# A change to a kernel

A Trainium2 kernel in Tile. Each change is traced through the code before it is run; then its result is given, and at the end why.

## The inputs

From the reference program:

~~~python
D_MODEL = 1024
BATCH = 1
SEQ = 256
DEPTH = 4
DEC_BATCH = 1
DEC_SEQ = 64
PAST_LEN = 256
CHUNK = 64
N_MIXERS = 3
N_RET = (DEPTH + 2) // 3
N_POOL = (DEPTH + 1) // 3
N_ATT = DEPTH // 3
D_FF = 2816
EPS = 1e-6
RET_HEADS = 4
RET_DK = D_MODEL // RET_HEADS
RET_DV = 2 * D_MODEL // RET_HEADS
ROPE_BASE = 10000.0
POOL_WINDOWS = (2, 4, 8, 16)
POOL_GROUPS = 4
POOL_GC = D_MODEL // POOL_GROUPS
POOL_BUF = 15
ATT_HEADS = 16
ATT_HD = D_MODEL // ATT_HEADS
LEFT_CHUNKS = 8
BAND_ROWS = LEFT_CHUNKS * CHUNK
REL_MIN = -(CHUNK - 1)
REL_MAX = 256
REL_SIZE = REL_MAX - REL_MIN + 1
NEG_INF = -1e30
kernel_name = 'hybrid_streaming_encoder_step'
F32 = jnp.float32
_drawn_inputs = setup_inputs
def setup_inputs(seed: int = 0) -> dict:
    key = jax.random.key(seed)
    ks = jax.random.split(key, 26)
    def nrm(k, shape, scale):
        return jax.random.normal(k, shape, F32) * scale
    wc = min(BAND_ROWS, PAST_LEN)
    d = D_MODEL
    return {
        'x_prompt': nrm(ks[0], (BATCH, SEQ, d), 1.0),
        'x_sample': nrm(ks[1], (DEC_BATCH, DEC_SEQ, d), 1.0),
        'c_prompt': nrm(ks[2], (BATCH, d), 1.0),
        'c_sample': nrm(ks[3], (DEC_BATCH, d), 1.0),
        'state_ret': nrm(ks[4], (N_RET, DEC_BATCH, RET_HEADS, RET_DK, RET_DV), 0.5),
        'state_pool': nrm(ks[5], (N_POOL, DEC_BATCH, POOL_BUF, d), 1.0),
        'cache_att_k': nrm(ks[6], (N_ATT, DEC_BATCH, wc, ATT_HEADS, ATT_HD), 1.0),
        'cache_att_v': nrm(ks[7], (N_ATT, DEC_BATCH, wc, ATT_HEADS, ATT_HD), 1.0),
        'norm_g': 1.0 + nrm(ks[8], (DEPTH, 3, d), 0.02),
        'ada_w': nrm(ks[9], (DEPTH, d, 9 * d), 0.5 * d ** -0.5),
        'ada_b': nrm(ks[10], (DEPTH, 9 * d), 0.02),
        'ffn1_w_in': nrm(ks[11], (DEPTH, d, 2 * D_FF), d ** -0.5),
        'ffn1_w_out': nrm(ks[12], (DEPTH, D_FF, d), D_FF ** -0.5),
        'ffn2_w_in': nrm(ks[13], (DEPTH, d, 2 * D_FF), d ** -0.5),
        'ffn2_w_out': nrm(ks[14], (DEPTH, D_FF, d), D_FF ** -0.5),
        'ret_w_in': nrm(ks[15], (N_RET, d, 6 * d), d ** -0.5),
        'ret_w_out': nrm(ks[16], (N_RET, 2 * d, d), (2 * d) ** -0.5),
        'ret_gn_g': 1.0 + nrm(ks[17], (N_RET, RET_HEADS, RET_DV), 0.02),
        'pool_w': nrm(ks[18], (N_POOL, POOL_GROUPS, POOL_GC, POOL_GC), POOL_GC ** -0.5),
        'pool_b': nrm(ks[19], (N_POOL, d), 0.02),
        'pool_scale': 1.0 + nrm(ks[20], (N_POOL, d), 0.02),
        'att_w_qkv': nrm(ks[21], (N_ATT, d, 3 * d), d ** -0.5),
        'att_w_o': nrm(ks[22], (N_ATT, d, d), d ** -0.5),
        'att_q_g': 1.0 + nrm(ks[23], (N_ATT, ATT_HD), 0.02),
        'att_k_g': 1.0 + nrm(ks[24], (N_ATT, ATT_HD), 0.02),
        'att_rel_bias': nrm(ks[25], (N_ATT, ATT_HEADS, REL_SIZE), 0.5),
    }
def setup_inputs(seed=0):
    import zlib
    import numpy as np
    out = dict(_drawn_inputs(seed))
    spreads = {}
    factors = {'cache_att_k': 2.8, 'ret_gn_g': 8.0, 'pool_b': 4.746, 'pool_scale': 8.0, 'att_q_g': 8.0}
    for name, (base, spread) in spreads.items():
        noise = np.random.default_rng([zlib.crc32(name.encode()), seed]).standard_normal(out[name].shape)
        drawn = base * np.exp(spread * noise) if base else spread * noise
        out[name] = __import__('jax').numpy.asarray(drawn.astype(out[name].dtype))
    for name, factor in factors.items():
        out[name] = (out[name] * factor).astype(out[name].dtype)
    return out
~~~

## The kernel

This version passes the check below. Parts that the changes do not touch are left out, as marked.

~~~python
import heapq
from collections import deque
from contextlib import ExitStack
import numpy as np
import concourse.bass as bass
import concourse.tile as tile
from concourse import mybir
from concourse._compat import with_exitstack
F32 = mybir.dt.float32
F32R = mybir.dt.float32r
I32 = mybir.dt.int32
AF = mybir.ActivationFunctionType
ALU = mybir.AluOpType
AX = mybir.AxisListType
PSUM = bass.MemoryType.PSUM
P = 128
D = 1024
KT = D // P
NP_, NS = 256, 64
NT = NP_ + NS
SEQS = ((0, NP_), (NP_, NT))
TOKT = ((0, 128), (128, 256), (256, 320))
NB = NT + 2
# ... lines 24 to 26 left out
FT = DFF // P
EPS = 1e-6
RH, RDK, RDV = 4, 256, 512
WINDOWS = (2, 4, 8, 16)
NBUF = 15
NPAIR = 8
HD = 64
REL_MIN, REL_MAX = -63, 256
NEG = -1e30
GAMMA = [1.0 - 2.0 ** (-5.0 - h) for h in range(RH)]
# ... lines 37 to 46 stand in the diff
def sub_tiles(kind, layer):
    j = layer // 3
    out = []
    if kind in ("ffn1", "ffn2"):
        wi, wo = kind + "_w_in", kind + "_w_out"
        for m in range(FT):
            for kt in range(KT):
                out.append((wi, layer, kt, m * P))
                out.append((wi, layer, kt, DFF + m * P))
        for m in range(KT):
            for kt in range(FT):
                out.append((wo, layer, kt, m * P))
    elif kind == "ret":
        for h in range(RH):
            for base, n, w in ((0, 2, RDK), (D, 2, RDK), (2 * D, 4, RDV), (4 * D, 4, RDV)):
# ... lines 62 to 68 stand in the diff
                for m in range(2):
                    out.append(("pool_w", (j, g), kt, m * P))
    else:
        for hp, part in att_columns():
# ... lines 73 to 89 stand in the diff
        starts.append(n)
        n += len(sub_tiles(kind, layer)) // 8
    return starts, n
def ada_plan(subs):
    starts, total = chunk_starts(subs)
    due, room = {}, [0.0] * total
    for n, (kind, layer) in enumerate(subs):
        w_in = {"ffn1": 44, "ffn2": 44, "ret": 48, "att": 24, "pool": 0}[kind]
        due[3 * n + 2] = starts[n] + w_in
        if n + 1 < len(subs):
# ... lines 100 to 102 left out
        for c in range(size):
            if 3 <= c < size - 2:
                room[starts[n] + c] = (ROOM_IN if c < w_in else ROOM_OUT)[kind[:3]]
# ... lines 106 to 117 left out
    at = 1.0
    for i, v in enumerate(on_pe):
        rest = min((due[u] - 2 - at) / (KT / PE_STEP * (k + 1)) for k, u in enumerate(on_pe[i:]))
        for kt in range(0, KT, PE_STEP):
            plan.setdefault(int(at), []).append(("a", v, kt))
            at += max(0.0, rest)
    return plan
def ada_layout(subs):
    return {v: what for todo in ada_plan(subs).values() for what, v, _ in todo} | {0: "a", 1: "a"}
class Consts:
    def __init__(self):
        self.at, self.parts, self.n = {}, [], 0
    def add(self, name, a):
        a = np.asarray(a, np.float32).reshape(P, -1)
        self.at[name] = (self.n, self.n + a.shape[1])
        self.parts.append(a)
        self.n += a.shape[1]
def constants():
# ... lines 136 to 142 left out
    own = (np.arange(P) >= NP_ - NPOOL + P) & (np.arange(P) < NT - NPOOL + P)
# ... lines 144 to 146 left out
def tables():
    c = Consts()
    half = RDK // 2
    inv = np.float32(10000.0) ** (-np.arange(half, dtype=np.float32) / np.float32(half))
    ang = np.arange(NT, dtype=np.float32)[None, :] * inv.astype(np.float32)[:, None]
# ... lines 152 to 161 left out
    c.add("qdec", np.broadcast_to(g ** (np.arange(NS) + 1.0)[None, None, :], (P, RH, NS)))
    return c
def windows():
    out = np.zeros((P, 4, 448))
    for g, w in enumerate(WINDOWS):
# ... lines 167 to 171 left out
        for i in range(NS):
# ... lines 173 to 176 left out
            out[first + NT + 1, g, c] = min(i + 1, w) / w - 1.0
    return out.astype(np.float32)
CONSTS, TABLES = constants(), tables()
class Stream:
    def __init__(self, k, subs):
        self.k, self.nc = k, k.nc
        self.plan = ada_plan(subs)
        _, self.total = chunk_starts(subs)
        self.units = [("a", 1, kt) for kt in range(KT)]
        self.units += [("a", 0, kt) for kt in range(6)] + [("m", 0)] + [("a", 0, kt) for kt in range(6, 8)]
        self.units += [("m", c) for c in range(1, min(AHEAD, self.total))]
        for n in range(self.total):
            todo = self.plan.get(n, [])
            if n + AHEAD < self.total:
                self.units.append(("m", n + AHEAD))
            self.units += [("a", v, i + kt) for what, v, i in todo if what == "a" for kt in range(PE_STEP)]
# ... lines 193 to 196 left out
        self.chunk, self.pos = -1, 8
        for _ in range(NRAW):
            self.load()
    def load(self):
        if self.next_load >= len(self.units):
            return
        u = self.units[self.next_load]
        self.next_load += 1
        t = self.k.raw.tile([P, 1024], F32, tag="raw", name="raw")
        src = self.k.wmain[u[1]] if u[0] == "m" else self.k.wada[u[1], u[2]]
        self.nc.sync.dma_start(out=t, in_=src)
        self.loaded.append((u, t))
# ... lines 209 to 218 left out
    def split_lo(self, c):
        if c < self.total:
            hi, t = self.split_t[c]
            lo = self.k.split.tile([P, 1024], F32R, tag="lo", name="lo")
            self.nc.vector.tensor_tensor(out=lo, in0=t, in1=hi.bitcast(F32), op=ALU.subtract)
            self.load()
            self.split_t[c][1] = lo
    def next_tile(self):
        return self.next_tiles(1)
    def next_tiles(self, n):
        if self.pos == 8:
            self.split_t.pop(self.chunk, None)
            self.chunk += 1
            self.pos = 0
            self.split_hi(self.chunk + AHEAD)
            self.k.tick()
            for what, v, i in self.plan.get(self.chunk, []):
# ... lines 236 to 243 stand in the diff
        hi, lo = self.split_t[self.chunk]
        s = slice(self.pos * P, (self.pos + n) * P)
        self.pos += n
        return hi[:, s], lo[:, s]
class Kernel:
    def __init__(self, ctx, tc, a, subs):
        self.tc, self.nc, self.a = tc, tc.nc, a
        self.subs = subs
# ... lines 252 to 258 stand in the diff
        self.mod = ctx.enter_context(tc.tile_pool(name="mod", bufs=4))
        self.small = ctx.enter_context(tc.tile_pool(name="small", bufs=2))
        self.twin = ctx.enter_context(tc.tile_pool(name="twin", bufs=NTWIN))
        self.wide = ctx.enter_context(tc.tile_pool(name="wide", bufs=NWIDE))
        self.mm = ctx.enter_context(tc.tile_pool(name="mm", bufs=2, space=PSUM))
        self.wk = ctx.enter_context(tc.tile_pool(name="wk", bufs=3, space=PSUM))
        self.adap = ctx.enter_context(tc.tile_pool(name="adap", bufs=1, space=PSUM))
        def load(name, shape):
            t = one.tile(shape, F32, tag=name, name=name)
            self.nc.sync.dma_start(out=t, in_=a[name])
# ... lines 269 to 274 stand in the diff
        cst = load("cst", [P, CONSTS.n])
# ... lines 276 to 281 stand in the diff
                lo, hi = TABLES.at[name]
                ap = tab[:, lo:hi]
                return ap.rearrange("p (a b) -> p a b", b=dims[1]) if dims else ap
            self.cos, self.sin = const("cos"), const("sin")
# ... lines 286 to 292 stand in the diff
        self.rx = one.tile([P, NPOOL], F32, tag="rx", name="rx")
        self.acc = one.tile([P, 384], F32, tag="acc", name="acc")
        self.cpad = one.tile([P, KT, 32], F32, tag="cpad", name="cpad")
        nc.vector.memset(self.rx, 1.0)
        nc.vector.memset(self.acc, 0.0)
        nc.vector.memset(self.cpad, 0.0)
        self.modv = {}
        self.ada_ps = None
    def mm3(self, out, hi, lo, xh, xl, start, stop):
        t = self.nc.tensor
        t.matmul(out=out, lhsT=hi, rhs=xh, start=start, stop=False)
# ... lines 304 to 318 stand in the diff
        return self.wide.tile([P, NT], F32, tag="wide", name=name)
    def parts(self, src):
        t = self.twins("part", F32R)
        hi, lo = t[:, 0, 0:NT], t[:, 1, 0:NT]
        self.nc.scalar.activation(out=hi, in_=src, func=AF.Copy)
        self.nc.vector.tensor_tensor(out=lo, in0=src, in1=hi.bitcast(F32), op=ALU.subtract)
        return hi, lo
    def parts_later(self, src, done):
        t = self.twins("part", F32R)
        hi, lo = t[:, 0, 0:NT], t[:, 1, 0:NT]
# ... lines 329 to 332 left out
        self.at(1, rest)
# ... lines 334 to 346 left out
    def at(self, delay, f):
        self.queued += 1
        heapq.heappush(self.queue, (self.now + delay, self.queued, f))
    def after_norm(self, delay, f):
        self.at(max(delay, self.rx_at - self.now), f)
    def tick(self):
        self.now += 1
        while self.queue and self.queue[0][0] <= self.now:
# ... lines 355 to 358 left out
    def ada_pe(self, v, kts):
        nc = self.nc
        for kt in kts:
            if kt == 0:
                self.ada_ps = self.adap.tile([P, 256], F32, tag="ada", name="ada")
            t = self.stream.take(("a", v, kt))
# ... lines 365 to 367 left out
            self.stream.load()
        if kts[-1] == KT - 1:
            tr = self.small.tile([P, KT, 32], F32, tag="adat", name="adat", bufs=1)
# ... lines 371 to 373 left out
    def ada_dve(self, v, i):
# ... lines 375 to 377 left out
        t = self.stream.take(("d", v, i))
        for s in range(2):
            nc.vector.scalar_tensor_tensor(out=self.junk, in0=t, scalar=1.0, in1=self.cb[:, s], op0=ALU.mult,
                                           op1=ALU.mult, accum_out=self.modv[v][:, i, s:s + 1])
        self.stream.load()
        if i == KT - 1:
            self.ada_end(v, self.modv[v], self.modv[v])
    def ada_end(self, v, o, src):
# ... lines 386 to 389 left out
        kind = self.subs[n][0]
# ... lines 391 to 396 left out
    def operand_hi(self, n, t):
        g = self.modv[3 * n + 1]
        for s, (b, e) in enumerate(SEQS):
            self.nc.scalar.activation(out=self.xh[:, t, b:e], in_=self.x[:, t, b:e], func=AF.Copy,
                                      scale=g[:, t, s:s + 1])
    def operand_lo(self, n, t):
        g = self.modv[3 * n + 1]
        for s, (b, e) in enumerate(SEQS):
# ... lines 405 to 407 left out
    def square(self, t):
        sq = self.acc if t == 0 else self.single("sq")
        self.nc.scalar.activation(out=sq[:, 0:NT], in_=self.x[:, t, :], func=AF.Square)
        return sq
    def add_square(self, t, sq):
        if t:
            self.nc.vector.tensor_tensor(out=self.acc[:, 0:NT], in0=self.acc[:, 0:NT], in1=sq[:, 0:NT], op=ALU.add)
    def shift_columns(self, n):
        nc = self.nc
        b = self.modv[3 * n]
        nc.scalar.activation(out=self.xh[:, :, NT:NB], in_=b, func=AF.Copy)
        nc.vector.tensor_tensor(out=self.xl[:, :, NT:NB], in0=b, in1=self.xh[:, :, NT:NB].bitcast(F32), op=ALU.subtract)
    def rstd(self, cols):
        ps = self.wk.tile([P, 512], F32, tag="wk", name="stat")
        for k, (b, e) in enumerate(cols):
            self.nc.tensor.matmul(out=ps[:, k:k + 1], lhsT=self.acc[:, b:e], rhs=self.ones, start=True, stop=True)
        m = self.small.tile([P, 3], F32, tag="m3", name="m3")
        self.nc.vector.tensor_scalar(out=m, in0=ps[:, 0:3], scalar1=1.0 / D, scalar2=EPS, op0=ALU.mult, op1=ALU.add)
        return self.rsqrt(m, 3)
    def begin(self):
        nc = self.nc
        st = {}
        def stat():
            st["y"] = self.rstd(tuple((P * k, P * k + P) for k in range(3)))
        def spread():
            y = st["y"]
            ps = self.wk.tile([P, 512], F32, tag="wk", name="rps")
            for k, (b, e) in enumerate(TOKT):
# ... lines 436 to 444 stand in the diff
        g = self.modv[3 * n + 2] if gain is None else gain
        for s, (b, e) in enumerate(SEQS):
            nc.vector.scalar_tensor_tensor(out=self.x[:, m, b:e], in0=ps[:, b:e], scalar=g[:, m, s:s + 1],
                                           in1=self.x[:, m, b:e], op0=ALU.mult, op1=ALU.add)
        self.after_residual(n, m)
    def after_residual(self, n, m):
        if n + 1 == len(self.subs):
            self.nc.scalar.dma_start(out=self.a["yt"][:, m], in_=self.x[:, m])
            return
        self.operand_hi(n + 1, m)
# ... lines 455 to 458 left out
        self.unfinished = rest
        if m == KT - 1:
            self.finish_operand()
        else:
            self.at(1, self.finish_operand)
    def finish_operand(self):
        f, self.unfinished = self.unfinished, None
        if f is not None:
            f()
    def project(self, ps, ncol=NB):
        for kt in range(KT):
            hi, lo = self.stream.next_tile()
# ... lines 471 to 475 left out
                                     in1=self.rx[:, None, 0:NB].to_broadcast([P, n, NB]), op=ALU.mult)
        return [t[:, i] for i in range(n)]
    def shifted(self, t, func=AF.Identity):
        for s, (b, e) in enumerate(SEQS):
            self.nc.scalar.activation(out=t[:, b:e], in_=t[:, b:e], func=func, bias=t[:, NT + s:NT + s + 1])
        return t
    def ffn(self, n):
        nc = self.nc
        hid = []
        def evac(ps):
# ... lines 486 to 492 stand in the diff
        self.begin()
        for m in range(FT):
            ps = self.banks()
            for kt in range(KT):
                for i in range(2):
                    hi, lo = self.stream.next_tile()
                    self.mm3(ps[:, i, 0:NB], hi, lo, self.xh[:, kt, 0:NB], self.xl[:, kt, 0:NB], kt == 0, kt == KT - 1)
            self.after_norm(1, lambda ps=ps: evac(ps))
        for m in range(KT):
            po = self.bank()
            for kt in range(FT):
                hi, lo = self.stream.next_tile()
                if m == 0 and kt == 0:
                    if n + 1 < len(self.subs):
                        self.shift_columns(n + 1)
                if kt >= len(hid):
                    self.flush()
                h, l = hid[kt]
                self.mm3(po[:, 0:NT], hi, lo, h, l, kt == 0, kt == FT - 1)
            self.residual(n, m, po)
    def retention(self, n, layer):
        nc, a, j = self.nc, self.a, layer // 3
        with self.tc.tile_pool(name=f"ret{n}", bufs=2) as rp:
            y1 = [None] * (4 * RH)
# ... lines 517 to 523 stand in the diff
        vt = rp.tile([P, 3, RDV], F32, tag="vt", name="vt", bufs=1)
        kd = rp.tile([P, 3, RDK], F32, tag="kd", name="kd", bufs=1)
        sd = rp.tile([P, 448], F32, tag="sd", name="sd", bufs=1)
        qd = rp.tile([P, 2, NS], F32, tag="qd", name="qd", bufs=1)
        mv = self.small.tile([P, 3, 2], F32, tag="mv", name="mv")
        def wk():
            return self.wk.tile([P, 512], F32, tag="wk", name="wk")
        def linear(ps, dst):
            dst += [self.shifted(t) for t in self.normed(ps)]
        def gated(ps):
            g.extend(self.shifted(t, AF.Silu) for t in self.normed(ps))
        def rotate(z):
            z0, z1 = (t[:, 0:NT] for t in z)
            r = self.twins("rot")
            r0, r1 = r[:, 0, 0:NT], r[:, 1, 0:NT]
# ... lines 539 to 548 left out
        def k_rows(ts):
            ps = wk()
            for i, t in enumerate(ts):
                b, e = TOKT[t]
                for d in range(2):
                    nc.tensor.transpose(out=ps[0:e - b, 256 * i + P * d:256 * i + P * d + P], in_=k[d][:, b:e],
                                        identity=self.ident)
            for i, t in enumerate(ts):
                for b, e, o in halves(t):
                    nc.scalar.activation(out=kd[o:o + e, t, :], in_=ps[b:e, 256 * i:256 * i + 256], func=AF.Copy,
                                         scale=self.kdec[b:e, h, t:t + 1])
        def v_rows(t):
            b, e = TOKT[t]
            ps = wk()
            for i in range(4):
                nc.tensor.transpose(out=ps[0:e - b, P * i:P * i + P], in_=v[i][:, b:e], identity=self.ident)
            for b, e, o in halves(t):
                nc.scalar.activation(out=vt[o:o + e, t, :], in_=ps[b:e, :], func=AF.Copy)
        def scores():
            ps = wk()
# ... lines 569 to 576 left out
            for d in range(2):
                nc.vector.tensor_tensor(out=qd[:, d], in0=q[d][:, NP_:NT], in1=self.qdec[:, h, :], op=ALU.mult)
        def attend(t):
            if t == 0:
                nc.vector.memset(mv, 1.0)
            r = TOKT[t][1] - TOKT[t][0]
            ps = wk()
            pairs = (((sd[:, 0:128], vt[:, 0]),), ((sd[:, 128:256], vt[:, 0]), (sd[:, 256:384], vt[:, 1])),
                     ((qd[:, 0], s0[:, 0]), (qd[:, 1], s0[:, 1]), (sd[0:NS, 384:448], vt[0:NS, 2])))[t]
            for i, (w, x) in enumerate(pairs):
                nc.tensor.matmul(out=ps[0:r, :], lhsT=w, rhs=x, start=i == 0, stop=i == len(pairs) - 1)
            o.append(ps)
            st = self.small.tile([P, 6], F32, tag="bn", name="bn")
            nc.vector.bn_stats(out=st[0:r], in_=ps[0:r, :])
            nc.vector.bn_aggr(out=mv[0:r, t, :], in_=st[0:r])
        def group_norm():
# ... lines 593 to 597 left out
            for t, (b, e) in enumerate(TOKT):
                r = e - b
                u = rp.tile([P, RDV], F32, tag="on", name="on", bufs=3)
# ... lines 601 to 603 left out
        def gate(i):
            ps = wk()
            for t, (b, e) in enumerate(TOKT):
                nc.tensor.transpose(out=ps[:, b:e], in_=on[t][0:e - b, P * i:P * i + P],
                                    identity=self.ident[0:e - b, 0:e - b])
            c = 16 * j + 4 * h + i
            y = self.single("y")
            nc.vector.scalar_tensor_tensor(out=y, in0=ps[:, 0:NT], scalar=self.vecs[:, c:c + 1], in1=g[i][:, 0:NT],
                                           op0=ALU.mult, op1=ALU.mult)
            y1[4 * h + i] = self.parts(y)
        def state_prompt(d):
            ps = wk()
            for t in range(2):
                nc.tensor.matmul(out=ps, lhsT=kd[:, t, P * d:P * d + P], rhs=vt[:, t], start=t == 0, stop=t == 1)
            st = rp.tile([P, RDV], F32, tag="st", name="st", bufs=3)
            nc.scalar.activation(out=st, in_=ps, func=AF.Copy)
            nc.gpsimd.dma_start(out=a["ret_p"][j, h, d], in_=st)
        def state_sample():
            ps = [wk(), wk()]
# ... lines 623 to 625 left out
            for d in range(2):
                st = rp.tile([P, RDV], F32, tag="st", name="st", bufs=3)
                nc.vector.scalar_tensor_tensor(out=st, in0=s0[:, d], scalar=float(GAMMA[h] ** 64), in1=ps[d],
                                               op0=ALU.mult, op1=ALU.add)
                nc.gpsimd.dma_start(out=a["ret_s"][j, h, d], in_=st)
        def columns(f):
            ps = self.banks()
            for i in range(2):
                self.project(ps[:, i])
            self.after_norm(1, lambda: f(ps))
        s0 = None
# ... lines 637 to 673 stand in the diff
            if kt == nk - 1:
                self.residual(n, m, ps[m])
    def pooling(self, n, layer):
        nc, a = self.nc, self.a
        v = nc.vector
        cols = ((0, P), (P, 2 * P), (NPOOL - P, NPOOL))
        with self.tc.tile_pool(name=f"pool{n}", bufs=1) as pp:
            def one(name, shape):
                return pp.tile(shape, F32, tag=name, name=name)
            g, b = self.modv[3 * n + 1], self.modv[3 * n]
            win = one("win", [P, 4, 448])
            nc.gpsimd.dma_start(out=win, in_=a["win"])
            buf = one("buf", [P, KT, 16])
            nc.gpsimd.dma_start(out=buf, in_=a["buf"])
            nc.scalar.activation(out=self.xh[:, :, NB:NPOOL], in_=buf, func=AF.Copy)
            v.tensor_tensor(out=self.xl[:, :, NB:NPOOL], in0=buf, in1=self.xh[:, :, NB:NPOOL].bitcast(F32),
                            op=ALU.subtract)
            gain, add = one("gain", [P, KT, 2]), one("add", [P, KT, 2])
            rows = one("rows", [P, KT, 2, NBUF])
            for s, (_, e) in enumerate(SEQS):
                v.tensor_tensor(out=gain[:, :, s], in0=self.modv[3 * n + 2][:, :, s], in1=self.vecs[:, 40:48],
                                op=ALU.mult)
# ... lines 696 to 705 stand in the diff
                        c = 4 * q + 2 * i + kt
                        for t, (c0, c1) in enumerate(cols):
                            self.mm3(ps[t, q][:, 256 * i:256 * i + 256], self.xh[:, c, c0:c1], self.xl[:, c, c0:c1],
                                     hi, lo, kt == 0, kt == 1)
                if q == 0:
                    y = self.rstd(cols)
                    v.tensor_tensor(out=y[:, 2:3], in0=y[:, 2:3], in1=self.own, op=ALU.mult)
                    v.tensor_tensor(out=y[:, 2:3], in0=y[:, 2:3], in1=self.rest, op=ALU.add)
                    for m in range(KT):
                        for s, (c0, c1) in enumerate(SEQS):
                            nc.gpsimd.tensor_scalar(out=self.x[:, m, c0:c1], in0=self.x[:, m, c0:c1],
                                                    scalar1=add[:, m, s:s + 1], scalar2=None, op0=ALU.add)
            if n + 1 < len(self.subs):
                self.shift_columns(n + 1)
            for t in range(3):
                nc.scalar.activation(out=u[t][:, 0:512], in_=ps[t, 0], func=AF.Copy, scale=y[:, t:t + 1])
# ... lines 722 to 728 stand in the diff
                self.residual(n, m, po, gain)
            rp = self.wk.tile([P, 512], F32, tag="wk", name="rps")
            for t, (c0, c1) in enumerate(TOKT):
                o = c0 - cols[t][0]
                nc.tensor.matmul(out=rp[:, c0:c1], lhsT=y[:, t:t + 1].to_broadcast([P, P]),
                                 rhs=self.ident[:, o:o + c1 - c0], start=True, stop=True)
            full = [P, KT, NBUF]
            for s, (_, e) in enumerate(SEQS):
                r = rows[:, :, s]
                v.tensor_tensor(out=r, in0=r, in1=rp[:, None, e - NBUF:e].to_broadcast(full), op=ALU.mult)
                v.tensor_tensor(out=r, in0=r, in1=g[:, :, s:s + 1].to_broadcast(full), op=ALU.mult)
                v.tensor_tensor(out=r, in0=r, in1=b[:, :, s:s + 1].to_broadcast(full), op=ALU.add)
            nc.gpsimd.dma_start(out=a["pool_o"], in_=rows)
    def attention(self, n, layer):
# ... lines 743 to 753 stand in the diff
        fb, fs, ck, cv, vt, pr, pt = (None,) * 7
        z = {}
        def start():
            nonlocal fb, fs, ck, cv, vt, pr, pt
            fb = ap.tile([P, 2, 384], F32, tag="fb", name="fb")
            nc.gpsimd.dma_start(out=fb, in_=a["fb"][:, hp])
            nc.gpsimd.memset(fb[0:64, :, 320:384], NEG)
            fs = ap.tile([P, NT], F32, tag="fs", name="fs")
            nc.gpsimd.dma_start(out=fs, in_=a["fs"][:, hp])
# ... lines 763 to 770 stand in the diff
            nc.gpsimd.dma_start(out=cv, in_=a["cv"][:, :, P * hp:P * hp + P])
        def wk():
            return self.wk.tile([P, 512], F32, tag="wk", name="wk")
        def linear(ps, names):
            sq = self.twins("sq") if names == "qk" else None
            for i, (t, name) in enumerate(zip(self.normed(ps), names)):
                z[name] = self.shifted(t)[:, 0:NT]
                if name == "v":
                    nc.gpsimd.dma_start(out=a["v_o"][hp], in_=z[name])
                else:
                    z[name + "2"] = sq[:, i]
                    nc.scalar.activation(out=z[name + "2"][:, 0:NT], in_=z[name], func=AF.Square)
        def stats():
            ps = wk()
            for i, s in enumerate(("q2", "k2")):
                for t, (b, e) in enumerate(TOKT):
                    c = 6 * i + 2 * t
                    for o in ((0,) if e - b == P else (0, 64)):
                        nc.tensor.matmul(out=ps[o:o + e - b, c:c + 2], lhsT=z[s][:, b:e], rhs=self.blk,
                                         start=True, stop=True)
            m = self.small.tile([P, 12], F32, tag="m12", name="m12")
            ts(out=m, in0=ps[:, 0:12], scalar1=1.0 / HD, scalar2=EPS, op0=ALU.mult, op1=ALU.add)
            y = z["y"] = self.rsqrt(m, 12)
            rq = z["rq"] = self.small.tile([P, 6], F32, tag="rq", name="rq")
            ts(out=rq, in0=y[:, 0:6], scalar1=HD ** -0.5, scalar2=None, op0=ALU.mult)
        def v_rows():
            ps = wk()
            for t, (b, e) in enumerate(TOKT):
# ... lines 799 to 804 stand in the diff
                r = e - b
                w = z["y"][0:r, 6 + 2 * t:8 + 2 * t]
                for i in range(2):
                    nc.tensor.matmul(out=ps[64 * i:64 * i + 64, b:e], lhsT=w[:, i:i + 1].to_broadcast([r, 64]),
                                     rhs=self.ident[0:r, 0:r], start=True, stop=True)
            t = self.twins("keys")
            kn, kq = t[:, 0, 0:NT], t[:, 1, 0:NT]
            nc.vector.scalar_tensor_tensor(out=kn, in0=z["k"], scalar=self.vecs[:, 49:50], in1=ps[:, 0:NT],
                                           op0=ALU.mult, op1=ALU.mult)
            ts(out=kq, in0=kn, scalar1=self.vecs[:, 48:49], scalar2=None, op0=ALU.mult)
            nc.gpsimd.dma_start(out=a["k_o"][hp], in_=kn)
            z["kq"] = kq
            ts(out=ck, in0=ck, scalar1=self.vecs[:, 48:49], scalar2=None, op0=ALU.mult)
        def softmax(parts):
# ... lines 819 to 821 left out
            for i, p in enumerate(parts):
# ... lines 823 to 825 left out
            for i, p in enumerate(parts):
# ... lines 827 to 829 left out
        def prompt_scores():
            q, k = z["q"], z["kq"]
            parts = []
            for e in range(2):
                ps = wk()
# ... lines 835 to 837 left out
                for t, (b, f) in enumerate(((0, 128), (128, 384))):
                    p = pr[:, 384 * e + b:384 * e + f]
# ... lines 840 to 842 left out
        def sample_scores():
            ps = wk()
# ... lines 845 to 849 left out
            p = pr[:, 768:1088]
            for e in range(2):
                r = slice(64 * e, 64 * e + 64)
                scored(p[r], ps[r, 0:NT], z["rq"][r, 4 + e:5 + e], fs[r])
            softmax([p])
        def turn(e):
            ps = wk()
            src = [pr[:, c:min(c + P, 1088)] for c in range(384 * e, min(384 * e + 384, 1088), P)]
            for i, p in enumerate(src):
                r = p.shape[1]
                nc.tensor.transpose(out=ps[0:r, P * i:P * i + P], in_=p, identity=self.ident)
            if e < 2:
                nc.scalar.activation(out=pt[e], in_=ps[:, 0:384], func=AF.Copy)
            else:
                nc.scalar.activation(out=pt[e][:, 0:256], in_=ps[:, 0:256], func=AF.Copy)
                nc.scalar.activation(out=pt[e][0:NS, 256:384], in_=ps[0:NS, 256:384], func=AF.Copy)
        def values():
            ps = wk()
            for e in range(2):
                r = slice(64 * e, 64 * e + 64)
                s = pt[2].rearrange("p (t x) -> p t x", t=3)[:, :, 64 * e:64 * e + 64]
                for out, pairs in ((ps[r, 0:128], ((vt[:, 0, r], pt[e][:, 0:128]),)),
                                   (ps[r, 128:256], ((vt[:, 0, r], pt[e][:, 128:256]), (vt[:, 1, r], pt[e][:, 256:384]))),
                                   (ps[r, 256:320], ((cv[:, 0, r], s[:, 0]), (cv[:, 1, r], s[:, 1]),
                                                     (vt[0:NS, 2, r], s[0:NS, 2])))):
# ... lines 875 to 880 stand in the diff
                self.project(ps[:, i])
            self.after_norm(1, lambda: linear(ps, names))
# ... lines 883 to 899 stand in the diff
    k.ada_pe(1, range(KT))
    for t in range(KT):
        k.operand_hi(0, t)
        k.operand_lo(0, t)
    k.ada_pe(0, range(0, 6))
    k.stream.split_hi(0)
    k.stream.split_lo(0)
    k.ada_pe(0, range(6, 8))
    k.shift_columns(0)
    for c in range(1, AHEAD):
# ... lines 910 to 917 stand in the diff
        elif kind == "ret":
            k.retention(n, layer)
        elif kind == "pool":
            k.pooling(n, layer)
        else:
            k.attention(n, layer)
@with_exitstack
def kernel_body(ctx, tc, a, subs=SUBS):
    with tc.manual_schedule():
        build(ctx, tc, a, subs)
def feature_major(v, n):
    return np.ascontiguousarray(np.asarray(v).reshape(n, KT, P).transpose(2, 0, 1))
def lay_out(inputs, subs=SUBS):
    i = {k: np.asarray(v) for k, v in inputs.items()}
    f = np.float32
    tiles = [t for kind, layer in subs for t in sub_tiles(kind, layer)]
    wmain = np.empty((len(tiles) // 8, P, 8, P), f)
    for n, (w, j, kt, col) in enumerate(tiles):
        wmain[n // 8, :, n % 8] = i[w][j][kt * P:(kt + 1) * P, col:col + P]
    wmain = wmain.reshape(-1, P, 1024)
    nv = 3 * len(subs)
    wada = np.empty((nv, KT, P, 1024), f)
    layout = ada_layout(subs)
    for v in range(nv):
        w = i["ada_w"][v // 9][:, (v % 9) * D:(v % 9 + 1) * D]
        if layout[v] == "a":
            wada[v] = w.reshape(KT, P, KT, 4, 32).transpose(0, 1, 3, 2, 4).reshape(KT, P, 1024)
        else:
            wada[v] = w.reshape(D, KT, P).transpose(1, 2, 0)
# ... lines 947 to 950 left out
    fb = np.stack([rbx[:, p:p + 384][:, ::-1] for p in range(P)], axis=0)
    fs = fb[0:NS, :, 0:NT].reshape(NS, NPAIR, 2, NT)
    qg, kg = i["att_q_g"][0], i["att_k_g"][0]
    vecs = np.concatenate([
        feature_major(i["ret_gn_g"].reshape(4, D), 4).reshape(P, 32),
# ... lines 956 to 959 left out
    return {
        "wmain": wmain, "wada": wada,
        "xt": x.reshape(NT, KT, P).transpose(2, 1, 0),
        "ct": c.reshape(2, KT, P).transpose(2, 1, 0),
        "cb": np.broadcast_to(c[None], (P, 2, D)),
        "norm_gt": feature_major(i["norm_g"].reshape(3 * DEPTH, D), 3 * DEPTH)[..., None],
        "ada_bt": feature_major(i["ada_b"].reshape(9 * DEPTH, D), 9 * DEPTH)[..., None],
# ... lines 967 to 969 left out
        "s0": i["state_ret"][:, 0].reshape(2, RH, 2, P, RDV).transpose(0, 1, 3, 2, 4),
        "win": windows(),
        "buf": np.concatenate([i["state_pool"][0, 0], np.zeros((1, D), f)]).reshape(16, KT, P).transpose(2, 1, 0),
        "ckt": i["cache_att_k"][0, 0].reshape(NP_, NPAIR, P).transpose(2, 1, 0),
        "cv": i["cache_att_v"][0, 0].reshape(2, P, D).transpose(1, 0, 2),
        "fb": fb.reshape(P, NPAIR, 2, 384),
        "fs": fs.transpose(2, 0, 1, 3).reshape(P, NPAIR, NT),
    }
OUTS = {
    "yt": (P, KT, NT),
    "ret_p": (2, RH, 2, P, RDV),
    "ret_s": (2, RH, 2, P, RDV),
    "pool_o": (P, KT, 2, NBUF),
    "k_o": (NPAIR, P, NT),
    "v_o": (NPAIR, P, NT),
}
def kernel(**inputs):
# ... lines 987 to 1000 left out
    y = got["yt"].transpose(2, 1, 0).reshape(NT, D)
    ko = got["k_o"].transpose(2, 0, 1).reshape(NT, 16, HD)
    vo = got["v_o"].transpose(2, 0, 1).reshape(NT, 16, HD)
    pool = got["pool_o"].transpose(2, 3, 1, 0).reshape(2, NBUF, D)
    c = np.ascontiguousarray
    return (c(y[None, :NP_]), c(y[None, NP_:]),
            got["ret_p"].reshape(2, 1, RH, RDK, RDV), got["ret_s"].reshape(2, 1, RH, RDK, RDV),
            c(pool[None, 0:1]), c(pool[None, 1:2]),
            c(ko[None, None, :NP_]), c(vo[None, None, :NP_]), c(ko[None, None, NP_:]), c(vo[None, None, NP_:]))
~~~

## The check

Each version is built for the chip and then run in the instruction-level simulator with its race detector on. The run must end, and the outputs must be finite and agree with the reference within bounds. A version can fail by a data race, a semaphore race, a deadlock, NaN or inf, wrong values, a read of memory that it has not written, or a refusal by the build. The simulator fills memory that was never written with NaN and refuses most reads of bytes that still belong to an earlier tile. Tile gives a tile its slot at its first write; tiles of one tag take their slots in the order in which the code first writes them, while other ready work may be reordered; a deadlock over slots is found when the kernel is built. The race detector takes semaphore waits and drains, with what follows from them, as order. Queue order serves between TensorE's matmuls and transposes, except in the row-tile case below; on another engine it does not order a compute instruction's write after an earlier compute instruction's read, whatever the distance. It also counts as data races, when nothing orders them, two engines on one PSUM bank and 32-partition quadrant, reads included; two matmuls from different row tiles of one tiling mode into one bank and quadrant; and two Pool instructions in which different Q7 cores both read or both write the same 16 partitions, the cores being counted from each operand's start partition. A wait on an engine's compute instruction covers its earlier compute instructions. Most reads of SBUF or PSUM bytes last written under another tensor's name are refused, padding included.

## Change 1, to the kernel above

~~~diff
--- before.py
+++ after.py
@@ -37,10 +37,19 @@
 SUBS = []
 for _i in range(DEPTH):
     SUBS += [("ffn1", _i), (("ret", "pool", "att")[_i % 3], _i), ("ffn2", _i)]
-PE_STEP=1
-ROOM_IN = {"ffn": 0.4, "ret": 0.1, "poo": 0.0, "att": 0.0}
-ROOM_OUT = {"ffn": 0.6, "ret": 0.4, "poo": 0.0, "att": 0.3}
+PE_STEP = 1
+ROOM_IN = {"ffn": 0.4, "ret": 0.2, "poo": 0.0, "att": 0.0}
+ROOM_OUT = {"ffn": 0.6, "ret": 0.5, "poo": 0.0, "att": 0.3}
 AHEAD = 3
+STAT_AT = 5
+SPREAD_AT = 8
+RET_DELAYS = (7, 8, 8, 4, 5, 8, 13, 2, 18, 14, 2, 20)
+ATT_EARLY = (4,)
+RET_EARLY = (9,)
+ATT_DELAYS = (3, 6, 8, 10, 12, 13, 14, 15)
+ATT_GAP = 3
+ATT_LATE = 5
+V_DELAY = 5
 NRAW = 6
 NTWIN, NWIDE = 24, 2
 NSPLIT = AHEAD + 1
@@ -62,7 +71,7 @@
                 for m in range(n):
                     for kt in range(KT):
                         out.append(("ret_w_in", j, kt, base + h * w + m * P))
-        out += [("ret_w_out", j, kt, m * P) for m, kt in out_order(4 * RH, 12)]
+        out += [("ret_w_out", j, kt, m * P) for m, kt in out_order(4 * RH, RET_EARLY)]
     elif kind == "pool":
         for g in range(4):
             for kt in range(2):
@@ -73,17 +82,17 @@
             for base in ((0, D), (2 * D,))[part]:
                 for kt in range(KT):
                     out.append(("att_w_qkv", j, kt, base + hp * P))
-        out += [("att_w_o", j, kt, m * P) for m, kt in out_order(NPAIR, 6)]
+        out += [("att_w_o", j, kt, m * P) for m, kt in out_order(NPAIR, ATT_EARLY)]
     return out
 def out_order(nk, early):
-    out = [(m, kt) for kts in (range(early), range(early, nk)) for m in range(4) for kt in kts]
+    cuts = (0, *early, nk)
+    out = [(m, kt) for a, b in zip(cuts, cuts[1:]) for m in range(4) for kt in range(a, b)]
     return out + [(m, kt) for m in range(4, KT) for kt in range(nk)]
 def att_columns():
-    late = (NPAIR - 3, NPAIR - 2, NPAIR - 1)
     out = [(0, 0), (1, 0), (0, 1), (1, 1)]
     for hp in range(2, NPAIR):
-        out += [(hp, 0)] if hp in late else [(hp, 0), (hp, 1)]
-    return out + [(hp, 1) for hp in late]
+        out += [(hp, 0)] if hp >= ATT_LATE else [(hp, 0), (hp, 1)]
+    return out + [(hp, 1) for hp in range(ATT_LATE, NPAIR)]
 def chunk_starts(subs):
     starts, n = [], 0
     for kind, layer in subs:
@@ -236,8 +245,8 @@
                 if what == "a":
                     self.k.ada_pe(v, range(i, i + PE_STEP))
         elif self.pos == 4:
+            self.split_lo(self.chunk + AHEAD)
             self.k.tick()
-            self.split_lo(self.chunk + AHEAD)
             for what, v, i in self.plan.get(self.chunk, []):
                 if what == "d":
                     self.k.ada_dve(v, i)
@@ -252,7 +261,7 @@
         self.wmain, self.wada = a["wmain"], a["wada"]
         self.now, self.queued, self.queue = 0, 0, []
         self.rx_at = 0
-        self.unfinished, self.half = None, None
+        self.unfinished = None
         one = self.one = ctx.enter_context(tc.tile_pool(name="one", bufs=1))
         self.raw = ctx.enter_context(tc.tile_pool(name="raw", bufs=NRAW))
         self.split = ctx.enter_context(tc.tile_pool(name="split", bufs=NSPLIT))
@@ -269,6 +278,7 @@
             return t
         nc = self.nc
         self.ct = load("ct", [P, KT, 2])
+        self.stream = Stream(self, subs)
         self.x = load("xt", [P, KT, NT])
         self.norm_g = load("norm_gt", [P, 3 * DEPTH, KT, 1])
         self.ada_b = load("ada_bt", [P, 9 * DEPTH, KT, 1])
@@ -276,6 +286,8 @@
         self.ident, self.blk, self.ones = cst[:, 0:P], cst[:, P:P + 2], cst[:, P + 2:P + 3]
         self.own, self.rest = cst[:, P + 3:P + 4], cst[:, P + 4:P + 5]
         def load_late():
+            self.cb = load("cb", [P, 2, D])
+            self.at(6, lambda: nc.scalar.activation(out=self.cb, in_=self.cb, func=AF.Silu))
             tab = load("tab", [P, TABLES.n])
             self.vecs = load("vecs", [P, 52])
             def const(name, *dims):
@@ -286,7 +298,6 @@
             self.dec, self.kdec = const("dec", RH, 256), const("kdec", RH, 3)
             self.qdec = const("qdec", RH, NS)
         self.load_late = load_late
-        self.cb = one.tile([P, 2, D], F32, tag="cb", name="cb")
         self.junk = one.tile([P, D], F32, tag="junk", name="junk")
         self.xh = one.tile([P, KT, NPOOL], F32R, tag="xh", name="xh")
         self.xl = one.tile([P, KT, NPOOL], F32R, tag="xl", name="xl")
@@ -304,15 +315,12 @@
         t.matmul(out=out, lhsT=hi, rhs=xl, start=False, stop=False)
         t.matmul(out=out, lhsT=lo, rhs=xh, start=False, stop=stop)
     def banks(self):
-        self.half = None
         return self.mm.tile([P, 2, 512], F32, tag="mm", name="mm")
     def bank(self):
-        if self.half is None:
-            t = self.banks()
-            self.half = t[:, 1]
-            return t[:, 0]
-        t, self.half = self.half, None
-        return t
+        return self.banks()[:, 0]
+    def four_banks(self):
+        t = (self.banks(), self.banks())
+        return [t[i % 2][:, i // 2] for i in range(4)]
     def twins(self, name, dt=F32, n=2):
         return self.twin.tile([P, n, NB], dt, tag="twin", name=name)
     def single(self, name):
@@ -436,9 +444,9 @@
                 nc.tensor.matmul(out=ps[:, b:e], lhsT=y[:, k:k + 1].to_broadcast([P, P]), rhs=self.ident[:, 0:e - b],
                                  start=True, stop=True)
             nc.vector.tensor_copy(out=self.rx[:, 0:NT], in_=ps[:, 0:NT])
-        self.at(5, stat)
-        self.at(8, spread)
-        self.rx_at = self.now + 8
+        self.at(STAT_AT, stat)
+        self.at(SPREAD_AT, spread)
+        self.rx_at = self.now + SPREAD_AT
     def residual(self, n, m, ps, gain=None):
         nc = self.nc
         self.finish_operand()
@@ -486,7 +494,7 @@
             g, u = self.normed(ps)
             self.shifted(g, AF.Silu)
             self.shifted(u)
-            self.at(1, lambda: combine(g[:, 0:NT], u[:, 0:NT]))
+            self.at(2, lambda: combine(g[:, 0:NT], u[:, 0:NT]))
         def combine(g, u):
             nc.vector.tensor_tensor(out=u, in0=u, in1=g, op=ALU.mult)
             self.parts_later(u, hid.append)
@@ -517,7 +525,7 @@
             self.begin()
             for h in range(RH):
                 self.retention_head(rp, j, h, y1)
-            self.out_projection(n, 4 * RH, 12, y1)
+            self.out_projection(n, 4 * RH, RET_EARLY, y1)
     def retention_head(self, rp, j, h, y1):
         nc, a = self.nc, self.a
         q, k, v, g, o, on = [], [], [], [], [], []
@@ -637,37 +645,37 @@
         def load_state():
             nonlocal s0
             s0 = rp.tile([P, 2, RDV], F32, tag="s0", name="s0", bufs=1)
-            nc.gpsimd.dma_start(out=s0, in_=a["s0"][j, h])
+            (nc.gpsimd if h else nc.sync).dma_start(out=s0, in_=a["s0"][j, h])
         self.at(12, load_state)
         for z in (q, k):
             columns(lambda ps, z=z: linear(ps, z))
             self.after_norm(1, lambda z=z: rotate(z))
-        self.at(7, lambda: k_rows((0, 1)))
-        self.at(8, scores)
-        self.at(9, lambda: k_rows((2,)))
+        self.at(RET_DELAYS[0], lambda: k_rows((0, 1)))
+        self.at(RET_DELAYS[1], scores)
+        self.at(RET_DELAYS[2], lambda: k_rows((2,)))
         for _ in range(2):
             columns(lambda ps: linear(ps, v))
         for t in range(3):
-            self.at(4 + t, lambda t=t: v_rows(t))
-            self.at(7 + t, lambda t=t: attend(t))
-        self.at(9, group_norm)
+            self.at(RET_DELAYS[3] + t, lambda t=t: v_rows(t))
+            self.at(RET_DELAYS[4] + t, lambda t=t: attend(t))
+        self.at(RET_DELAYS[5], group_norm)
         last = h == RH - 1
         for i in range(4):
-            self.at(13 + (1 if last else 2) * i, lambda i=i: gate(i))
+            self.at(RET_DELAYS[6] + (1 if last else RET_DELAYS[7]) * i, lambda i=i: gate(i))
         for d in range(2):
-            self.at(18 + d if last else 14 + 2 * d, lambda d=d: state_prompt(d))
-        self.at(20, state_sample)
+            self.at(RET_DELAYS[8] + d if last else RET_DELAYS[9] + RET_DELAYS[10] * d, lambda d=d: state_prompt(d))
+        self.at(RET_DELAYS[11], state_sample)
         for _ in range(2):
             columns(gated)
     def out_projection(self, n, nk, early, operands):
-        ps = {}
+        ps = dict(enumerate(self.four_banks()))
         for i, (m, kt) in enumerate(out_order(nk, early)):
             hi, lo = self.stream.next_tile()
             if i == 0 and n + 1 < len(self.subs):
                 self.shift_columns(n + 1)
             if operands[kt] is None:
                 self.flush()
-            if kt == 0:
+            if kt == 0 and m >= 4:
                 ps[m] = self.bank()
             h, l = operands[kt]
             self.mm3(ps[m][:, 0:NT], hi, lo, h, l, kt == 0, kt == nk - 1)
@@ -696,10 +704,11 @@
                 v.tensor_tensor(out=add[:, :, s], in0=gain[:, :, s], in1=self.vecs[:, 32:40], op=ALU.mult)
                 nc.scalar.activation(out=rows[:, :, s], in_=self.x[:, :, e - NBUF:e], func=AF.Copy)
             u = [one(f"u{t}", [P, D]) for t in range(3)]
-            ps = {}
+            four = self.four_banks()
+            ps = {(t, 0): four[t] for t in range(3)} | {(0, 1): four[3]}
             for q in range(2):
-                for t in range(3):
-                    ps[t, q] = (self.wk.tile([P, 512], F32, tag="wk", name="pm") if q == 1 and t else self.bank())
+                if q == 1:
+                    ps |= {(t, 1): self.wk.tile([P, 512], F32, tag="wk", name="pm") for t in (1, 2)}
                 for i in range(2):
                     for kt in range(2):
                         hi, lo = self.stream.next_tiles(2)
@@ -722,7 +731,7 @@
             for t in range(3):
                 v.tensor_scalar(out=u[t][:, 512:D], in0=ps[t, 1], scalar1=y[:, t:t + 1], scalar2=None, op0=ALU.mult)
             for m in range(KT):
-                po = self.bank()
+                po = self.wk.tile([P, 512], F32, tag="wk", name="pw") if m % 2 else self.bank()
                 for t, (w0, w1, b0, b1) in enumerate(((0, 256, 0, 256), (256, 384, 128, 256), (384, 448, 256, 320))):
                     nc.tensor.matmul(out=po[:, b0:b1], lhsT=u[t][:, P * m:P * m + P], rhs=win[:, m // 2, w0:w1],
                                      start=t != 1, stop=t != 0)
@@ -743,11 +752,12 @@
         nc, a = self.nc, self.a
         with self.tc.tile_pool(name=f"att{n}", bufs=2) as ap:
             o1 = [None] * NPAIR
+            self.chain = 0
             self.begin()
             pairs = [self.attention_pair(ap, hp, o1) for hp in range(NPAIR)]
             for hp, part in att_columns():
                 pairs[hp][part]()
-            self.out_projection(n, NPAIR, 6, o1)
+            self.out_projection(n, NPAIR, ATT_EARLY, o1)
     def attention_pair(self, ap, hp, o1):
         nc, a = self.nc, self.a
         ts = nc.vector.tensor_scalar
@@ -763,8 +773,8 @@
             ck = ap.tile([P, NP_], F32, tag="ck", name="ck")
             nc.gpsimd.dma_start(out=ck, in_=a["ckt"][:, hp])
             vt = ap.tile([P, 3, P], F32, tag="vt", name="vt")
-            pr = ap.tile([P, 1088], F32, tag="pr", name="pr")
-            pt = [ap.tile([P, 384], F32, tag=f"pt{e}", name="pt", bufs=1) for e in range(3)]
+            pr = ap.tile([P, 1152], F32, tag="pr", name="pr")
+            pt = [pr[:, 384 * e:384 * e + 384] for e in range(3)]
         def old_values():
             nonlocal cv
             cv = ap.tile([P, 2, P], F32, tag="cv", name="cv")
@@ -799,6 +809,7 @@
                 nc.tensor.transpose(out=ps[0:e - b, P * t:P * t + P], in_=z["v"][:, b:e], identity=self.ident)
             nc.scalar.activation(out=vt[:, 0:2].rearrange("p a b -> p (a b)"), in_=ps[:, 0:256], func=AF.Copy)
             nc.scalar.activation(out=vt[0:NS, 2], in_=ps[0:NS, 256:384], func=AF.Copy)
+            meet()
         def keys():
             ps = wk()
             for t, (b, e) in enumerate(TOKT):
@@ -875,6 +886,10 @@
                     for i, (w, x) in enumerate(pairs):
                         nc.tensor.matmul(out=out, lhsT=w, rhs=x, start=i == 0, stop=i == len(pairs) - 1)
             o1[hp] = self.parts(ps[:, 0:NT])
+        def meet():
+            z["met"] = z.get("met", 0) + 1
+            if z["met"] == 2:
+                self.at(1, values)
         def columns(names):
             ps = self.banks()[:, 0:len(names)]
             for i in range(len(names)):
@@ -883,17 +898,18 @@
         def first():
             start()
             columns("qk")
-            for delay, f in ((4, stats), (7, keys), (9, prompt_scores), (10, sample_scores), (11, old_values), (13, lambda: turn(0)),
-                             (14, lambda: turn(1)), (15, lambda: turn(2)), (17, values)):
-                self.at(delay, f)
+            self.chain = max(self.now, self.rx_at - 1, self.chain + ATT_GAP)
+            steps = (stats, keys, prompt_scores, sample_scores, lambda: turn(0), lambda: turn(1), lambda: turn(2), meet)
+            self.at(self.chain - self.now + 6, old_values)
+            for delay, f in zip(ATT_DELAYS, steps):
+                self.at(self.chain - self.now + delay, f)
         def second():
             columns("v")
-            self.at(5, v_rows)
+            self.at(V_DELAY, v_rows)
         return first, second
 def build(ctx, tc, a, subs=SUBS):
     k = Kernel(ctx, tc, a, subs)
     nc = k.nc
-    k.stream = Stream(k, subs)
     nc.scalar.activation(out=k.cpad[:, :, 0:2], in_=k.ct, func=AF.Silu)
     for t in range(KT):
         k.add_square(t, k.square(t))
@@ -910,8 +926,6 @@
         k.stream.split_hi(c)
         k.stream.split_lo(c)
     k.load_late()
-    nc.gpsimd.dma_start(out=k.cb, in_=a["cb"])
-    nc.scalar.activation(out=k.cb, in_=k.cb, func=AF.Silu)
     for n, (kind, layer) in enumerate(subs):
         if kind in ("ffn1", "ffn2"):
             k.ffn(n)
~~~

### Trace

1. The diff, in order:
   - Constants: the room for ada work in retention grows; delays and cut points get names.
   - `out_order` and `att_columns`: the order of weight tiles. `ATT_LATE = 5` gives the same late pairs 5, 6, 7.
   - `next_tiles`: `split_lo` comes before `tick` (tags `lo`, `raw`).
   - `Kernel.__init__`: `Stream` is built earlier; `cb` is loaded on sync in `load_late`, with Silu at tick 6.
   - `bank`/`four_banks`: PSUM tag `mm`.
   - `begin`: same 5 and 8. `ffn`: combine delay 1 to 2.
   - Retention: delays; the first `s0` load goes on sync.
   - `out_projection` and pooling: `four_banks`, and `wk` tiles for odd m.
   - Attention: `pt` becomes slices of `pr` [P, 1152]; `chain`, `meet`, new delays.

2. Are weights consumed in the order laid out? `sub_tiles` and `out_projection` both call `out_order` with the same tuple. For attention `cuts = (0, 4, 8)`: 16 tiles of kt 0..3, then 16 of kt 4..7, then m 4..7. For retention `(0, 9, 16)`. Each (m, kt) occurs once and kt stays ascending per m, so start and stop hold. `lay_out` uses the same plan.

3. The early `Stream` needs `k.raw`, `wmain`, `wada` and `nc`; all are set before `self.stream = Stream(self, subs)`. Its six loads fill six `raw` slots. No printed line of the constructor needs a later field.

4. Can `ada_dve` read `cb` before Silu? Ticks are 2c+1 at pos 8 and 2c+2 at pos 4 of chunk c. Silu runs in tick 6, chunk 2. Room is given only where `3 <= c`, so on the printed lines a "d" item starts at chunk 3 at the earliest. The rest of the plan is left out. The load writes `cb` under its own tile before Silu reads it.

5. `split_lo` before `tick`: `lo` of chunk+3 takes the slot of chunk-1, popped already. The plan items are still taken after both, so the order of `take` is unchanged.

6. PSUM: `mm` 2 slots of 2 banks, `wk` 3, `adap` 1, total 8. `four_banks` gives t0 bank 0, t1 bank 0, t0 bank 1, t1 bank 1: four accumulation groups in four banks, so no `start` clears another group's bits (the Trainium skill's PSUM page puts the clearing at one bank by quadrants). t0 is free after m=2 and t1 after m=3; m=4 and m=5 take them. The last v projection's tile is read by `linear` one tick after it ends, in the tick of the first output tile, before t1's first write.

7. Pooling: q=0 uses four[0..2], q=1 uses four[3] and two `wk`. The statistics tile is the third `wk`. `pw` tiles at m=1, 3, 5 reuse slots whose readers (the rstd input, u) were already issued. `residual` reads columns 0..319, all written.

8. Retention, head start 0: q and k end at 8, k_rows 15, scores 16, k_rows((2,)) 16. v ends at 16: v_rows 20, 21, 22; attend 21, 22, 23; group_norm 24. Each attend follows its own vt block. `wk` order is a0, v1, a1, v2, a2: v2 reuses the slot of v1, and a2 that of v2, both transient. Three `o` tiles are held until 24 with nothing printed asking for a fourth. Gates are at 29, 31, 33, 35 against g at 21 and 25. state_sample at 36 is next-head tick 12, queued before that head's `load_state`. The last head's gates end at 32; y1[12] is asked for at about tick 34.

9. FFN: the last evac is at 89, combine 91, append 92; kt=21 of m=0 is tile 21, tick 94. Live twins stay at 22 parts plus one pair, within 24.

10. Attention `pr`/`pt`: `turn(e)` transposes columns 384e onwards, then writes the same columns from PSUM. The copy waits for the transposes that fill its input. For e=2 the third block writes rows 0..63 of columns 1024..1151; `values` reads `s[0:NS, 2]`, exactly those rows. Columns 1088..1151 are not read before that write.

11. Attention ticks, base 0: first ends at 4, 8, 16, 22, 28, 34, 38, 42; second at 10, 12, 18, 24, 30, 44, 46, 48. chain is 7, 10, 16, 22, 28, 34, 38, 42. Linear for pair 0 is at 8 and stats at 10; the data is there. values: 23, 26, 32, 38, 44, 50, 54, 58.

12. Does a slot wait on later code? `pr` has 2 slots. pr2 is at 24 after values(0) at 23; pr3 at 30 after 26; pr6 at 46 after 44. pr7 is at 42+8 = 50 and values(5) is at 50, pushed later, so `prompt_scores(7)` is issued first and its write of pr7 waits for a read that is issued after it. Is that a cycle? The `wk` order in tick 50 is turn(0) of pair 6, two tiles of prompt_scores(7), values(5). The last takes turn(0)'s slot, freed by a ScalarE copy that comes before. The matmuls of values(5) need vt5 (tick 49), pt (46..48) and cv5 (issued at 40), and no result of the blocked write. TensorE meets no matmul depending on pr7 before them. It resolves.

13. The same for `vt`: v_rows(2) is at 23, pushed before values(0) at 23. The ScalarE copy into vt2 waits for values(0). `wk` runs turn(0)1, keys(2), turn(1)1, v_rows(2), values(0): the last takes the slot of keys(2), freed by the earlier key product. Its pt data is from ticks 19..21. No cycle. vt7 at 53 follows values(5).

14. `cv`: cv2 is issued at 22 against values(0) at 23, cv7 at 48 against values(5) at 50. The Pool queue stalls, but values needs only the older cv. Forward waits of this kind already occur with fb7, written at 38 while fb5 is read at 42; fs7 waits for sample_scores(5) at 44, and cv5 at 40 queues behind it and is needed only at 50. No cycle.

15. `out_projection` asks for o1[6] at tile 18, tick 53; values(6) is at 54, so `flush` runs. Its body is left out; the printed queue then holds turns, the meet of pair 7 and values(6), and values(7) is pushed during the drain. A drain of the heap serves this.

16. Space: `pr` grows by 512 bytes over two slots, three `pt` tiles of 1536 go; attention shrinks.

17. No race or stale read was found. The riskiest new access is pr7's write, issued ahead of values(5); the free third `wk` slot and the earlier turn copy close it. What remains is the builder's handling of the forward slot waits and the unseen `flush`. The forecast is a pass, with a slot deadlock as the main alternative.

Verdict before the run: it passes the check (chance of passing: 72 in 100).

### Result

The version passed the check.

## Why change 1 passed

A near version deadlocked:

~~~text
DeadlockException: Deadlock detected!
Tile fb_17248 (needed by I-17249, InstDMACopy from kernel.py::769) is waiting for a slot of tag 'fb' (without tag= or offset=, a tile's tag is its name) of pool 'att7' (bufs=2); all of that tag's slots are held by fb_16908, fb_17069.
Tile pr_16916 (needed by I-17388, InstTensorScalarPtr from kernel.py::840) is waiting for a slot of tag 'pr' (without tag= or offset=, a tile's tag is its name) of pool 'att7' (bufs=2); all of that tag's slots are held by pr_16573, pr_16723.
[cut]
~~~

From that version to this one:

~~~diff
--- before.py
+++ after.py
@@ -47,7 +47,7 @@
 ATT_EARLY = (4,)
 RET_EARLY = (9,)
-ATT_DELAYS = (3, 6, 8, 10, 12, 13, 13, 15)
+ATT_DELAYS = (3, 6, 8, 10, 12, 13, 14, 15)
 ATT_GAP = 3
-ATT_LATE = 3
+ATT_LATE = 5
 V_DELAY = 5
 NRAW = 6
~~~

The place most likely to break is the pair of `pr` slots. Since `pt` became slices of `pr`, a slot is held until `values`, which `meet` releases only after `v_rows`.

With `ATT_LATE = 5` the tightest request is pair 7's. `prompt_scores` runs at tick 42 + 8 = 50 and waits for `values` of pair 5, due in that same tick but pushed later. Pair 5's v columns end at 44, its `linear` runs at 45 and `v_rows` at 49. Everything `values` needs is therefore issued before the blocked write.

The near version's `ATT_LATE = 3` puts pair 3's v columns after every `first`. Recounted, they end at 40, so `linear` is at 41, `v_rows` at 45 and `values` at 46. Pair 5's `prompt_scores` comes at 30 + 8 = 38. Its blocked write sits ahead of pair 3's v evacuation, likely on the same in-order Vector queue (part of `normed` is left out), and that evacuation is what would free the slot.

The message fits: pr_16916 waits, likely pair 5's, with pairs 3 and 4 holding. fb_17248, likely pair 7's, waits behind it. The changed `turn(2)` delay is likely incidental; no run separates it. The deciding rule, slots freed only by already reachable readers, comes from code and message.

On a chip. No chip run of this version is shown, and a pass in the simulator leaves that open.

The trace in hindsight. Step 12 decided it: pair 7's `pr` write against `values` of pair 5, both at tick 50, with `vt` of pair 5 ready from tick 49. Recounting gives the same ticks for the chain, `values`, `cv` and `fb`. Step 15 rested on the left-out body of `flush`, step 4 on the left-out part of the plan, and step 8 on "nothing printed asking for a fourth". The pass settles the doubts of step 17, the forward slot waits and `flush`, for the simulator and builder only.

To carry over. When scratch tiles are folded into a two-slot tile that lives until a late step, compare the tick of every request from the third on with the projection and evacuation that the last reader of the tile two before it needs. Under `tc.manual_schedule()` the wait is harmless only if all that this reader needs on the blocked write's engine is issued before that write.
